# A change to a kernel

A Trainium2 kernel in raw Bass. Each change is traced through the code before it is run; then its result is given, and at the end why.

## The inputs

From the reference program:

~~~python
D_MODEL = 1024
BATCH = 1
SEQ = 1024
DEPTH = 1
HEAD_DIM = 64
A_HEADS = 8
B_HEADS = 8
IDX_HEADS = 8
IDX_DIM = 64
DILATED_PATTERNS = ((128, 1), (512, 4), (2048, 16))
TOPK_MAX = 256
D_A = A_HEADS * HEAD_DIM
D_B = B_HEADS * HEAD_DIM
D_FF = ((8 * D_MODEL + 767) // 768) * 256
ROPE_THETA = 10000.0
RMS_EPS = 1e-6
BLOCK = 128
ATTN_SCALE = HEAD_DIM ** -0.5
IDX_SCALE = (IDX_DIM ** -0.5) * (IDX_HEADS ** -0.5)
IN_SPLITS = (D_A, D_A, D_A, D_B, HEAD_DIM, HEAD_DIM, IDX_HEADS * IDX_DIM, IDX_DIM, IDX_HEADS, D_MODEL, D_MODEL)
IN_OFFSETS = tuple(int(o) for o in np.cumsum(IN_SPLITS)[:-1])
D_IN = int(sum(IN_SPLITS))
MLA_HEADS = 4
MLA_NOPE = 128
MLA_ROPE = 64
MLA_V = 128
Q_LORA = D_MODEL // 4
KV_LORA = D_MODEL // 8
MLA_QK = MLA_NOPE + MLA_ROPE
MLA_WIDTH = MLA_HEADS * MLA_V
DIFF_HEADS = 4
DIFF_D = 64
DIFF_V = 2 * DIFF_D
DIFF_QK_WIDTH = DIFF_HEADS * 2 * DIFF_D
DIFF_WIDTH = DIFF_HEADS * DIFF_V
MIX_WIDTH = MLA_WIDTH + DIFF_WIDTH
D_FF_2 = 4 * D_MODEL
def setup_inputs(seed=0):
    out = dict(first_inputs(seed))
    for name, value in second_inputs(seed + 1).items():
        if name != "x":
            out[name + "_2"] = value
    return out
def setup_inputs(seed=0):
    import zlib
    import numpy as np
    out = dict(_drawn_inputs(seed))
    spreads = {}
    factors = {'norm_mix': 4.861,
     'norm_ffn': 2.951,
     'attn_norm_w_2': 2.816,
     'q_a_norm_w_2': 8.0,
     'kv_a_norm_w_2': 8.0,
     'mla_q_norm_w_2': 8.0,
     'mla_k_norm_w_2': 8.0,
     'diff_q_norm_w_2': 5.674,
     'diff_k_norm_w_2': 6.226,
     'diff_out_norm_w_2': 41.178,
     'mlp_norm_w_2': 9.195}
    for name, (base, spread) in spreads.items():
        noise = np.random.default_rng([zlib.crc32(name.encode()), seed]).standard_normal(out[name].shape)
        drawn = base * np.exp(spread * noise) if base else spread * noise
        out[name] = __import__('jax').numpy.asarray(drawn.astype(out[name].dtype))
    for name, factor in factors.items():
        out[name] = (out[name] * factor).astype(out[name].dtype)
    return out
~~~

## The kernel

This version passes the check below. Parts that the changes do not touch are left out, as marked.

~~~python
from contextlib import ExitStack
import math
import numpy as np
import concourse.bass as bass
from concourse import mybir
F32 = mybir.dt.float32
F32R = mybir.dt.float32r
ACT = mybir.ActivationFunctionType
ALU = mybir.AluOpType
AX = mybir.AxisListType
P = 128
T = 1024
D = 1024
QT = T // P
DC = D // P
HALF = 512
CH = P * DC
HD = 64
TOPK = 256
D_FF = 2816
D_FF2 = 4096
EPS = 1e-6
ATTN_SCALE = HD ** -0.5
IDX_SCALE = (HD ** -0.5) * (8 ** -0.5)
MLA_QK = 192
MLA_SCALE = MLA_QK ** -0.5
LAM_INIT = 0.8 - 0.6 * math.exp(0.0)
MASKED = -1e30
UNREACHABLE = -3e38
TAKEN = -3.4e38
SPAN = 1920
QA, KA, VA, QB, KB, VB, QI, KI, WI, GA, GB = 0, 512, 1024, 1536, 2048, 2112, 2176, 2688, 2752, 2760, 3784
CQ, CKV, KR, DQ, DK, DV = 0, 256, 384, 448, 960, 1472
GAINS = {"mix": (0, 8), "ffn": (8, 8), "final": (16, 8), "attn2": (24, 8), "mlp2": (32, 8), "q_a": (40, 2),
# ... lines 35 to 57 left out
    def __init__(self, sem, known):
        self.sem, self.known, self.count = sem, known, 0
    def mark(self, *key, by=1):
        self.count += by
        self.known[key] = self.count
        return self.sem, by
    def at(self, *key):
        return self.sem, self.known.get(key, 1) if self.known is not None else 1
    def loop(self, *key, total):
        self.known[key] = self.count
        self.count += total
        return self.count - total
    def base(self, *key):
        return self.known.get(key, 0)
def emit(nc, known, a):
    ctx = ExitStack()
    with ctx:
        _emit(nc, ctx, known, a)
def _emit(nc, ctx, known, a):
    base0 = (nc.sbuf_base + 63) // 64 * 64
    def at(name, offset, shape, dt=F32):
        return nc.alloc_sbuf_tensor_at(name, shape, dt, offset=base0 + offset)
    K = 1024
# ... lines 81 to 133 left out
    NB = {"x": X0, "r": R0, "y": X0 + 16 * K}
# ... lines 135 to 141 left out
    dqb = [at(f"dq{s}", G1 + 32 * K + 4 * K * s, [P, T]) for s in range(2)]
    dkb = [at(f"dk{s}", G1 + 40 * K + 4 * K * s, [P, T]) for s in range(2)]
    dvb = [at(f"dv{s}", G1 + 48 * K + 4 * K * s, [P, QT, P]) for s in range(2)]
    dpt = [at(f"dpt{s}", G1 + 56 * K + 2 * K * s, [P, HALF]) for s in range(3)]
    dbias = [at(f"dbias{s}", R0 + 7680 * s, [P, SPAN]) for s in range(2)]
# ... lines 147 to 154 left out
    cll = at("cl_lo", G1 + 44 * K, [P, 3, T], F32R)
    mqn = [at(f"mqn{h}", G2 + 4 * K * h, [P, T]) for h in range(4)]
    mkn = [at(f"mkn{h}", G2 + 16 * K + 4 * K * h, [P, T]) for h in range(4)]
    mqr = [at(f"mqr{p}", G2 + 32 * K + 4 * K * p, [P, T]) for p in range(2)]
    mkr = [at(f"mkr{p}", G2 + 40 * K + 4 * K * p, [P, T]) for p in range(2)]
    mvb = [at(f"mv{h}", G2 + 48 * K + 4 * K * h, [P, QT, P]) for h in range(4)]
    mpt = [at(f"mpt{s}", o, [P, HALF]) for s, o in enumerate((G2, G2 + 2 * K, G2 + 16 * K))]
    sqn = [at(f"sqn{s}", G1 + 16 * K + 4 * K * s, [P, T]) for s in range(2)]
    mrt = at("mrt", G1 + 24 * K, [P, T])
    mvf = at("mv_f", X0 + 28 * K, [P, T])
    sskv = at("ss_kv", G1 + 60 * K, [P, T])
    krz = at("kr_z", G1 + 56 * K, [P, T])
    yst = [at(f"yst{s}", R0 + 4 * K * s, [P, QT, P]) for s in range(2)]
    big = [ctx.enter_context(nc.psum_tensor(f"big{s}", [P, T], F32)) for s in range(2)]
    tbank = [ctx.enter_context(nc.psum_tensor(f"tbank{s}", [P, HALF], F32)) for s in range(2)]
    obank = [ctx.enter_context(nc.psum_tensor(f"obank{s}", [P, HALF], F32)) for s in range(2)]
    def dram(name, shape):
        return nc.dram_tensor(name, shape, F32, kind="Internal").ap()
    x_spill = dram("x_spill", [DC, P, T])
    g_spill = dram("g_spill", [2 * DC, P, T])
    b_row = dram("b_row", [4, 2 * T])
    b_spill = dram("b_spill", [4, P * 2 * T])
    def sig(name):
        return Signal(ctx.enter_context(nc.semaphore(name)), known.setdefault(name, {}))
    w_in_dma = [sig(f"w_loaded{s}") for s in range(2)]
    s_whi, s_wlo = sig("w_hi_done"), sig("w_lo_done")
    s_big = sig("big_done")
    s_rel = sig("big_released")
    s_arel = sig("big_read_act")
    s_tb, s_te = sig("tbank_done"), sig("tbank_read")
    s_o, s_oe = sig("obank_done"), sig("obank_read")
    s_cst = [sig(f"const{n}") for n in range(4)]
    s_xl = [sig(f"x_loaded{s}") for s in range(DC)]
    s_xsp = [sig(f"x_spilled{s}") for s in range(3)]
    s_sp = [sig(f"spilled{s}") for s in range(2)]
    s_bsp = [sig(f"bias_spilled{s}") for s in range(4)]
    s_brep = sig("bias_replicated")
    s_bl = [sig(f"bias_loaded{s}") for s in range(2)]
    s_gsp = [sig(f"gate_spilled{s}") for s in range(2)]
    s_gl = [sig(f"gate_loaded{s}") for s in range(2)]
    s_dup = sig("key_duplicated")
    s_tabl = sig("tables_loaded")
    s_out = [sig(f"out_stored{s}") for s in range(2)]
    s_nh, s_sq = sig("norm_hi"), sig("norm_square")
    s_nl = sig("norm_lo")
    s_ss = sig("squares_summed")
    s_r = sig("r_ready")
    s_dv = sig("dve_step")
    s_rot = sig("rope_added")
    s_swap, s_cos, s_sin = sig("halves_swapped"), sig("cosine_applied"), sig("sine_applied")
    s_cosp = sig("cosine_applied_pool")
    s_tab = sig("tables_scaled")
    s_relu, s_acc = sig("relu_done"), sig("acc_done")
    s_tk = sig("topk_step")
    s_sc, s_ex, s_nrm = sig("scores_shifted"), sig("exp_done"), sig("probs_ready")
    s_gt, s_sg = sig("gate_scaled"), sig("gate_done")
    s_mg, s_mgh, s_mgl = sig("merged"), sig("merged_hi"), sig("merged_lo")
    s_yh, s_yl = sig("y_hi"), sig("y_lo")
    s_mm, s_msq = sig("max_prepared"), sig("head_squares")
    s_hn = sig("head_normed")
    s_ptu = sig("pt_used")
    s_xres, s_fin = sig("x_reloaded"), sig("lambda_ready")
    w_in, w_in2 = a["w_in"][0], a["w_in_2"][0]
    def cols(w, c0, n=P, k0=0, kn=None):
        kn = w.shape[0] if kn is None else kn
        return w[k0:k0 + kn, c0:c0 + n].rearrange("(k p) m -> p k m", p=P)
    def raw(s, k, m, o=0):
        return w_raw[s][:, o:o + k * m].rearrange("p (k m) -> p k m", k=k)
    pieces = {}
    def std(name, w, c0, k0=0, kn=None):
        kn_ = w.shape[0] if kn is None else kn
        pieces[name] = lambda s: [(raw(s, kn_ // P, P), cols(w, c0, P, k0, kn_))]
    def mixed(name, w, parts):
        pieces[name] = lambda s: [(raw(s, DC, P)[:, :, m0:m0 + n], cols(w, c0, n)) for m0, c0, n in parts]
    std("qi0", w_in, QI)
    std("qi1", w_in, QI + P)
    mixed("kiwi", w_in, [(0, KI, HD), (HD, WI, 8)])
    std("qi2", w_in, QI + 2 * P)
    std("qi3", w_in, QI + 3 * P)
    for c in range(4):
        std(f"va{c}", w_in, VA + P * c)
        std(f"qa{c}", w_in, QA + P * c)
        std(f"ka{c}", w_in, KA + P * c)
    for j in range(DC):
        std(f"ga{j}", w_in, GA + P * j)
# ... lines 240 to 262 left out
    std("cq1", w_in2, CQ + P)
    std("ckv", w_in2, CKV)
    mixed("kr", w_in2, [(0, KR, HD), (HD, KR, HD)])
    uq = a["w_uq_2"][0]
    ukv = a["w_ukv_2"][0]
    pieces["uqr"] = lambda s: [(raw(s, 2, 4 * HD)[:, :, HD * h:HD * h + HD], cols(uq, MLA_QK * h + P, HD)) for h in range(4)]
    for h in range(4):
        pieces[f"mh{h}"] = lambda s, h=h: [(raw(s, 2, P), cols(uq, MLA_QK * h)),
                                           (raw(s, 2, P, 2 * P), ukv[:, 2 * P * h:2 * P * h + 2 * P].rearrange("p (k m) -> p k m", k=2))]
    for j in range(DC):
        std(f"out2_{j}", a["w_out_2"][0], P * j)
    for n, (f0, fn) in enumerate(groups2):
        for f in range(fn):
            std(f"up2_{f0 + f}", a["w_up_2"][0], P * (f0 + f))
        for j in range(DC):
            std(f"down2_{n}_{j}", a["w_down_2"][0], P * j, P * f0, P * fn)
    S = []
    add = lambda *x: S.append(x)
    for h in range(4):
        add("biasrow", h)
    for j in range(DC):
        add("xin", j)
    add("rope", "qi0")
    add("ss", "mix")
    add("tables", "b1")
    add("rope", "qi1")
    add("kiwi")
    add("lam")
    add("rope", "qi2")
    add("wi_t")
    add("idx", 0)
    add("rope", "qi3")
    add("idx", 1)
    add("lin", "va0")
    add("idx", 2)
    add("rope", "qa0")
    add("rope", "ka0")
    add("idx", 3)
    add("fill")
    rounds = [(i, r) for i in range(2, QT) for r in range(TOPK // 8)]
    cost = lambda i: 2 * (P * (i + 1) / 960.0 + 0.07)
    left = list(rounds)
    def topk(us):
        n0 = len(rounds) - len(left)
        t = 0.0
        while left and t + cost(left[0][0]) / 2 < us:
            t += cost(left.pop(0)[0])
        n1 = len(rounds) - len(left)
        if n1 > n0:
            add("topk", n0, n1)
    def topk_until(tile):
        n0 = len(rounds) - len(left)
        while left and left[0][0] < tile:
            left.pop(0)
        n1 = len(rounds) - len(left)
        if n1 > n0:
            add("topk", n0, n1)
    a_steps = {c: [("a", c, i, 0) for i in range(QT)] for c in range(4)}
    b_steps = [("b", c, i, 0) for i in range(QT) for c in range(4)]
    def pipeline(steps, filler={}, rest=0.0, before=None, carry=None):
        prev = carry
        for n, s in enumerate(steps):
            if before:
                before(s)
            add("sc", s)
            topk(rest * (s[2] + 1) / 2 + (FILL_TOPK if n in filler and filler[n][0][0] != "v_t" else 0.0) if rest else 0.0)
            add("nm", s)
            if prev:
                add("pv", prev)
            prev = s
            for f in filler.get(n, []):
                add(*f)
        return prev
    A_TOPK, B_TOPK, FILL_TOPK = 0.5, 2.0, 8.5
    add("v_t", "va0")
    carry = None
    gate = iter(range(16))
    for c in range(4):
        filler = {0: [("gate", next(gate))], 1: [("gate", next(gate))]}
        if c < 3:
            filler[2] = [("rope", f"qa{c + 1}")]
            filler[3] = [("rope", f"ka{c + 1}")]
            filler[5] = [("lin", f"va{c + 1}")]
            filler[6] = [("v_t", f"va{c + 1}")]
        carry = pipeline(a_steps[c], filler, A_TOPK, carry=carry)
    add("gate", next(gate))
    topk(FILL_TOPK)
    add("pv", carry)
    add("kbvb")
    topk(4.0)
    for c in range(4):
        add("rope", f"qb{c}")
        topk(8.0 if c < 3 else 2.0)
    add("vb_t")
    masked = set()
    def mask_for(s):
        i = s[2]
        if i not in masked:
            masked.add(i)
            if i >= 2:
                topk_until(i + 1)
                add("mask", i)
    filler = {n: [("gate", j)] for n, j in zip((1, 3, 5, 7, 9, 11, 13), gate)}
    carry = pipeline(b_steps, filler, B_TOPK, before=mask_for)
    add("pv", carry)
    add("ysplit")
    for j in range(DC):
        add("up", j)
    for j in range(DC):
        add("out", j)
    add("ss", "ffn")
    add("mlp1")
    d_steps = {h: [("d", h, g, 0) for g in range(4)] for h in range(4)}
    m_steps = {h: [("m", h, g, 0) for g in range(4)] for h in range(4)}
    add("lin", "dv0")
    add("ss", "final")
    add("ss", "attn2")
    add("lin", "dq0")
    for j in range(DC):
        add("x1", j)
    add("lin", "dk0")
    add("dnorm", "dq", 0)
    add("dnorm", "dk", 0)
    add("dv0")
    add("v_t", "dv0")
    carry = None
    for h in range(4):
        filler = {}
        if h == 3:
            filler[1] = [("donorm", h - 1)]
        if h < 3:
            filler[0] = [("lin", f"dv{h + 1}"), ("lin", f"dq{h + 1}")]
            filler[1] = [("v_t", f"dv{h + 1}")] + ([("donorm", h - 1)] if h else []) + [("lin", f"dk{h + 1}"), ("dnorm", "dq", h + 1)]
            filler[2] = [("dnorm", "dk", h + 1)]
        carry = pipeline(d_steps[h], filler, carry=carry)
    add("pv", carry)
    add("donorm", 3)
    add("lin", "cq0")
    add("tables", "b2")
    add("lin", "cq1")
    add("lin", "ckv")
    add("krope")
    add("ss", "q_a")
    add("ss", "kv_a")
    add("uqr")
    mnorms = [(q, h) for h in range(4) for q in "qk"]
    add("mh", 0)
    add("v_t", "mv0")
    add("mn1", "q", 0)
    add("mn1", "k", 0)
    add("mn2", "q", 0)
    add("mn2", "k", 0)
    add("mh", 1)
    add("v_t", "mv1")
    carry = None
    for h in range(4):
        filler = {}
        if h == 3:
            filler = {0: [("y2split", 4), ("y2split", 5)], 1: [("y2split", 6), ("y2split", 7)],
                      2: [("y2split", 0), ("y2split", 1), ("y2split", 2)]}
        if h < 3:
            filler[0] = [("mn1", "q", h + 1), ("mn2", "q", h + 1)]
            filler[1] = [("mn1", "k", h + 1), ("mn2", "k", h + 1)]
            if h < 2:
                filler[2] = [("mh", h + 2), ("v_t", f"mv{h + 2}")]
        carry = pipeline(m_steps[h], filler, carry=carry)
    add("pv", carry)
    add("y2split", 3)
    for j in range(DC):
# ... lines 432 to 436 left out
    def chunk_of(stage, x):
        if stage in ("rope", "lin"):
            return x[0]
        if stage in ("kiwi", "kbvb", "uqr"):
            return stage
        if stage == "krope":
            return "kr"
        if stage == "gate":
            return f"ga{x[0]}" if x[0] < DC else f"gb{x[0] - DC}"
        if stage in ("up", "mh", "out"):
            return f"{stage}{x[0]}"
        return f"out2_{x[0]}" if stage == "out2" else None
# ... lines 449 to 457 left out
    W = {name: w for w, name in enumerate(order)}
    NW = len(order)
# ... lines 460 to 482 left out
    def keys(st, i):
        return P * (i + 1) if st["causal"] else T
    def tgroups(st):
        last = st["tiles"][1] if st["causal"] else QT - 1
        return [[k for k in (k0, k0 + 1) if k <= last] for k0 in range(0, last + 1, 2)]
# ... lines 488 to 509 left out
    def gst(j):
        return gst_b[j % 2] if j in gates_in_b else gst_a
    def nb_of(key):
        if key in ("q_a", "kv_a"):
            return nb["y"]
        if key == "attn2":
            return nb["f"]
        return nb["x" if key == "mix" else "r"]
    def by_pool(key):
        return key[0][:2] in ("qa", "ka", "qb") and key[0] not in ("qa0", "ka0")
    def cos_of(key):
        return s_cosp if by_pool(key) else s_cos
    def head_norm(which, h):
        n, m = nb["y" if h else "f"], 0 if which == "dq" else 1
        return n["sq"][m], n["rt"] if h else nb["f"]["ss"]
    def ss_of(key):
        return sskv if key == "kv_a" else nb_of(key)["ss"]
    def root_of(key):
        return nb_of(key)["rt"]
    def r_of(key):
        return {"kv_a": rkv, "final": r_fin}.get(key, r_rep)
    def load_bias(sp, h):
        sp.wait_ge(*s_brep.at(3))
        rows = b_spill[h][127:127 + P * (2 * T - 1)].rearrange("(p m) -> p m", p=P)
        sp.dma_start(dbias[h % 2][:, :], rows[:, 0:SPAN]).then_inc(*s_bl[h % 2].mark(h, by=16))
# ... lines 535 to 537 left out
    def _(pe):
        jobs = []
        tn, on, pn = [0], [0], [0]
        def take(key, by):
            n = len(jobs)
            if n >= 2:
                last, reader = jobs[n - 2]
                pe.wait_ge(*reader.at(*last))
            jobs.append((key, by))
            pair[key] = n % 2
            return big[n % 2]
        def passes(out, m, slot, terms):
            total = len(terms)
            for n, (col, hi, lo, ready) in enumerate(terms):
                if ready is not None:
                    pe.wait_ge(*ready)
                for q, (w, x) in enumerate(((w_hi, hi), (w_hi, lo), (w_lo, hi))):
                    for h in range(2):
                        ins = pe.matmul(out[0:m, HALF * h:HALF * h + HALF], w[slot][:, col:col + m],
                                        x[:, HALF * h:HALF * h + HALF], start=(n == 0 and q == 0),
                                        stop=(n == total - 1 and q == 2))
            return ins
        def weight_job(name, key, m, terms, by=s_rel, end=True):
            w = W[name]
            pe.wait_ge(s_wlo.sem, w + 1)
            out = take(key, by)
            passes(out, m, w % 2, terms).then_inc(*s_big.mark(*key))
            if end:
                s_big.known[("w", w)] = s_big.count
        def chunk_terms(xh, xl, n=DC, k0=0, ready=None, col=0):
            return [(col + P * k, xh[:, k0 + k, :], xl[:, k0 + k, :], ready(k) if ready else None) for k in range(n)]
        def full_product(key, by, terms, ready=None):
            out = take(key, by)
            for n, (w, x) in enumerate(terms):
                if ready is not None and n == len(terms) - 1:
                    pe.wait_ge(*ready)
                for h in range(2):
                    ins = pe.matmul(out[:, HALF * h:HALF * h + HALF], w, x[:, HALF * h:HALF * h + HALF],
                                    start=n == 0, stop=n == len(terms) - 1)
            ins.then_inc(*s_big.mark(*key))
        def to_tokens(name, src, r0, m, ready, per_bank):
            pe.wait_ge(*ready)
            for b in range(QT // per_bank):
                if tn[0] >= 2:
                    pe.wait_ge(s_te.sem, tn[0] - 1)
                for q in range(per_bank):
                    i = per_bank * b + q
                    ins = pe.transpose(tbank[tn[0] % 2][:, m * q:m * q + m], src[r0:r0 + m, P * i:P * i + P],
                                       ident[r0:r0 + m, r0:r0 + m])
                ins.then_inc(*s_tb.mark("t", name, b))
                tn[0] += 1
# ... lines 589 to 591 left out
        def once(tag, *waits):
            if tag not in seen:
                seen.add(tag)
                for w in waits:
                    pe.wait_ge(*w)
        for stage, *x in S:
# ... lines 598 to 606 left out
            elif stage == "lam":
                pe.wait_ge(*s_mm.at("lamp"))
                out = take(("lam",), s_arel)
                pe.matmul(out[:, 0:2], ones[0:HD, :], lam_v[:, 4:6], start=True, stop=True).then_inc(*s_big.mark("lam"))
            elif stage == "xin":
                j, = x
# ... lines 613 to 652 left out
            elif stage == "idx":
                c, = x
                pe.wait_ge(*s_rot.at(f"qi{c}"))
                pe.wait_ge(*s_dup.at("kiwi"))
                for hh in range(2):
# ... lines 658 to 692 left out
            elif stage == "pv":
# ... lines 694 to 701 left out
                def transposed(t):
                    if t == 0:
                        for ti in range(2):
                            pe.wait_ge(*s_nrm.at(s, ti))
                    if tn[0] >= 2:
                        pe.wait_ge(s_te.sem, tn[0] - 1)
# ... lines 708 to 714 left out
                def product(t):
                    if t == 0 and on[0] >= 2:
                        pe.wait_ge(s_oe.sem, on[0] - 1)
                    pe.wait_ge(*s_te.at(s, t))
                    out, p = obank[on[0] % 2], st["pt"][pn[0] % 3]
# ... lines 720 to 724 left out
                                                start=kt == 0, stop=kt == last_kt)
                        else:
                            ins = pe.matmul(out[:, 0:2 * P], st["v"](kt, 0), p[:, c:c + 2 * P], start=kt == 0, stop=kt == last_kt)
                    ins.then_inc(*s_ptu.mark(s, t))
                    pn[0] += 1
                for t in range(len(groups)):
                    transposed(t)
                    if t:
                        product(t - 1)
                product(len(groups) - 1)
                s_ptu.known[("end", s)] = s_ptu.count
                on[0] += 1
            elif stage == "up":
                j, = x
                for half, part in enumerate("ab"):
                    weight_job(f"up{j}", ("up", j, part), P,
                               chunk_terms(g2h, g2l, 4, 4 * half, (lambda k: s_yl.at(4 * half + k)) if j == 0 else None,
                                           HALF * half), end=part == "b")
            elif stage == "out":
                j, = x
                weight_job(f"out{j}", ("out", j), P,
                           chunk_terms(g1h, g1l, ready=(lambda k: s_mgl.at("m", k)) if j == 0 else None))
            elif stage == "out2":
                j, = x
                weight_job(f"out2_{j}", ("out2", j), P,
                           [(P * k, g1h[:, k, :], g1l[:, k, :], s_yl.at("y2", k) if j == 0 else None) for k in Y2_ORDER])
            elif stage in ("mlp1", "mlp2"):
                one = stage == "mlp1"
                groups = groups1 if one else groups2
                pe.wait_ge(*s_nl.at("ffn" if one else "mlp2", DC - 1))
                assert len(jobs) % 2 == 1 or True
                for key, by in jobs[-2:]:
                    pe.wait_ge(*by.at(*key))
                for gi, (f0, fn) in enumerate(groups):
                    w0 = W[f"gate{f0}" if one else f"up2_{f0}"]
                    n_up = 2 * fn if one else fn
                    last = gi == len(groups) - 1
                    p0 = len(jobs) % 2
                    b0 = s_big.loop(stage, "up", gi, total=n_up)
                    r0 = s_rel.base(stage, "up", gi)
                    with pe.Fori(0, n_up // 2, 1) as i:
                        for u in range(2):
                            pe.wait_ge(s_wlo.sem, i * 2 + (w0 + u + 1))
                            pe.wait_ge(s_rel.sem, i * 2 + (r0 + u - 1))
                            passes(big[(p0 + u) % 2], P, (w0 + u) % 2, chunk_terms(g2h, g2l)).then_inc(s_big.sem, 1)
                    for n in range(n_up):
                        s_big.known[("w", w0 + n)] = b0 + n + 1
                    jobs.extend([None] * n_up)
                    w1 = w0 + n_up
                    n_down = DC
                    b1 = s_big.loop(stage, "down", gi, total=n_down)
                    r1 = s_rel.base(stage, "down", gi)
                    a1 = s_mgl.base(stage, gi)
                    with pe.Fori(0, n_down // 2, 1) as i:
                        for u in range(2):
                            pe.wait_ge(s_wlo.sem, i * 2 + (w1 + u + 1))
                            pe.wait_ge(s_rel.sem, i * 2 + (r1 + u - 1))
                            ready = (lambda k: (s_mgl.sem, a1 + k + 1) if k >= fn - 2 else None) if u == 0 else (lambda k: None)
                            passes(big[(p0 + u) % 2], P, (w1 + u) % 2, chunk_terms(g1h, g1l, fn, ready=ready)).then_inc(s_big.sem, 1)
                    for n in range(n_down):
                        s_big.known[("w", w1 + n)] = b1 + n + 1
                        if last:
                            s_big.known[(stage, n)] = b1 + n + 1
                    jobs.extend([((stage, n), s_rel) if last else None for n in range(n_down)])
                    for n in range(n_down):
                        if last:
                            pair[(stage, n)] = (p0 + n) % 2
                    pair[(stage, "p0", gi)] = p0
            elif stage == "dnorm":
                which, h = x
                pe.wait_ge(*s_msq.at(which, h))
# ... lines 796 to 824 left out
    def _(act):
        tn, pn, rn = [0], [0], [0]
        pt_log = []
        def split(w):
            if w >= NW:
                return
            act.wait_ge(*w_in_dma[w % 2].at(w))
            if w >= 2:
                act.wait_ge(*s_big.at("w", w - 2))
            act.activation(w_hi[w % 2][:, :], w_raw[w % 2][:, :], ACT.Copy).then_inc(*s_whi.mark(w))
# ... lines 835 to 848 left out
        def read_bank(key, dest, width, free=()):
            act.wait_ge(*s_tb.at(*key))
            for f in free:
                act.wait_ge(*f)
            src = tbank[tn[0] % 2][:, 0:width]
            if len(dest.shape) == 3:
                src = src.rearrange("p (i m) -> p i m", i=dest.shape[1])
            act.activation(dest, src, ACT.Copy).then_inc(*s_te.mark(*key))
            tn[0] += 1
        def root(key, mean, dest, free=(), final=None):
            final = dest if final is None else final
            if rt_log:
                act.wait_ge(*s_r.at(*rt_log[-1]))
            rt_log.append(key)
            act.wait_ge(*s_big.at(*key))
            for f in free:
                act.wait_ge(*f)
            act.activation(dest, big[pair[key]][:, :], ACT.Ln, scale=mean, bias=eps_c[:, :]).then_inc(*s_arel.mark(*key))
            act.wait_ge(*s_arel.at(*key))
            act.activation(final, dest, ACT.Exp, scale=-0.5).then_inc(*s_r.mark(*key))
        def exp_ln_tables():
            act.preload_act_table_set("natural_log_exp_and_others")
        swap_log, rt_log = [], []
        def take_out(key, rows):
            act.wait_ge(*s_big.at(*key))
            if not swap_log:
                act.wait_ge(*s_bsp[3].at(3))
            if swap_log:
                act.wait_ge(*s_swap.at(*swap_log[-1]))
                act.wait_ge(*(s_hn if swap_log[-1] in (("kiwi",), ("kbvb",)) else cos_of(swap_log[-1])).at(*swap_log[-1]))
            act.activation(zb[0:rows, :], big[pair[key]][0:rows, :], ACT.Copy).then_inc(*s_arel.mark(*key))
            swap_log.append(key)
        exps = []
        def exp_next():
            if exps:
                key, p, c = exps.pop(0)
                act.wait_ge(*s_rel.at(*key))
                act.activation(p, p, ACT.Exp, scale=-1.0, bias=mn[:, c:c + 1], accum_out=sm[:, c:c + 1]).then_inc(*s_ex.mark(*key))
        act.wait_ge(*s_mm.at("ones"))
        for stage, *x in S:
# ... lines 889 to 898 left out
            if stage == "gate":
# ... lines 900 to 904 left out
                if j in gates_in_b:
                    act.wait_ge(*s_rot.at("qb3"))
                act.activation(gst(j)[:, :], big[pair[(name,)]][:, :], ACT.Copy).then_inc(*s_arel.mark(name))
            elif stage == "lin" and x[0][:2] == "va":
# ... lines 909 to 928 left out
            elif stage == "ss" and x[0] == "attn2":
                t, u = nb["r"]["sq"]
                act.wait_ge(*s_rel.at("ss", "attn2"))
                act.activation(u[:, :], t[:, :], ACT.Ln, scale=1 / D, bias=eps_c[:, :]).then_inc(*s_arel.mark("ln", "attn2"))
                act.wait_ge(*s_arel.at("ln", "attn2"))
                act.activation(u[:, :], u[:, :], ACT.Exp, scale=-0.5).then_inc(*s_r.mark("ss", "attn2"))
            elif stage == "ss":
                key, = x
# ... lines 937 to 950 left out
            elif stage == "idx":
                c, = x
                for hh in range(2):
                    for i in range(2, QT):
                        key = ("idx", c, hh, i)
                        act.wait_ge(*s_big.at(*key))
                        if rn[0] >= 2:
                            act.wait_ge(s_acc.sem, rn[0] - 1)
                        n = P * (i + 1)
                        act.activation(rel[rn[0] % 2][:, 0:n], big[pair[key]][:, 0:n], ACT.Relu).then_inc(*s_arel.mark(*key))
# ... lines 961 to 981 left out
            elif stage == "ysplit":
                act.wait_ge(*s_oe.at(b_steps[-1]))
                for j in range(DC):
                    act.activation(g2h[:, j, :], ya[:, j, :] if j < 4 else yb[:, j - 4, :], ACT.Copy).then_inc(*s_yh.mark(j))
            elif stage == "y2split":
                j, = x
                act.wait_ge(*(s_oe.at(m_steps[j][-1]) if j < 4 else s_hn.at("do", j - 4)))
                act.wait_ge(*s_hn.at("mk", 3))
                act.activation(g1h[:, j, :], ym[:, j, :] if j < 4 else yd[:, j - 4, :], ACT.Copy).then_inc(*s_yh.mark("y2", j))
# ... lines 991 to 1049 left out
            elif stage == "dnorm":
# ... lines 1051 to 1054 left out
                if h:
                    act.wait_ge(*s_big.at("dnorm", which, h - 1))
                act.activation(sq[:, :], z[:, :], ACT.Square).then_inc(*s_msq.mark(which, h))
                prev = ("dq", h) if which == "dk" else (("do", h - 2) if h >= 2 else ("dk", h - 1))
                root(("dnorm", which, h), 1 / HD, rt[:, :], [s_hn.at(*prev)] if prev[1] >= 0 else [])
            elif stage == "donorm":
                h, = x
                act.wait_ge(*s_oe.at(d_steps[h][-1]))
                if h < 2:
                    act.wait_ge(*s_tb.at("t", f"dv{h + 2}", 1))
                if h:
                    act.wait_ge(*s_big.at("donorm", h - 1))
                act.activation(nb["y"]["ss"][:, :], yd[:, h, :], ACT.Square).then_inc(*s_msq.mark("do", h))
                root(("donorm", h), 1 / P, nb["y"]["rt"][:, :], [s_hn.at("dk", h + 1) if h < 3 else s_hn.at("do", 2)])
            elif stage == "mn1":
                which, h = x
                n = mnorms.index((which, h))
                z = (mqn if which == "q" else mkn)[h]
                act.wait_ge(*s_rel.at("mh", h, which))
                if n >= 2:
                    act.wait_ge(*s_big.at("mn", *mnorms[n - 2]))
                if which == "q" and h % 2 == 0:
                    act.wait_ge(*s_rot.at("uqr", h // 2))
                    act.activation(sqr[h // 2][:, :], mqr[h // 2][:, :], ACT.Square)
                if which == "k" and h == 0:
                    act.wait_ge(*s_rot.at("kr"))
                    act.activation(sqr[2][:, :], krb[:, :], ACT.Square)
                act.activation(sqn[n % 2][:, :], z[:, :], ACT.Square).then_inc(*s_msq.mark(which, h))
            elif stage == "mn2":
                which, h = x
                n = mnorms.index((which, h))
                root(("mn", which, h), 1 / MLA_QK, mrt[:, :],
                     [s_hn.at(*(("m" + mnorms[n - 1][0], mnorms[n - 1][1])))] if n else [])
            if stage == "lin" and x[0] in ("cq0", "cq1", "ckv"):
                n = {"cq0": 0, "cq1": 1, "ckv": 2}[x[0]]
                norm("kv_a" if n == 2 else "q_a", n % 2, cqf[n][:, :], s_rel.at(x[0]), "kv_a" if n == 2 else "q_a",
                     clh[:, n, :], [s_ss.at("q_a", 0)] if n == 2 else [])
    @block.vector
    def _(dve):
        def step(ins, *key):
            ins.then_inc(*s_dv.mark(*key))
            dve.wait_ge(s_dv.sem, s_dv.count)
        rot_log = []
        on = [0]
        def rope(key, z, rows, ready):
            if rot_log:
                dve.wait_ge(*s_rot.at(*rot_log[-1]))
            else:
                for n in range(3):
                    dve.wait_ge(*s_bsp[n].at(n))
            rot_log.append(key)
            if by_pool(key):
                return
            dve.wait_ge(*ready)
            dve.tensor_tensor(rot1[0:rows, :], z[0:rows, :], cosr[0:rows, :], ALU.mult).then_inc(*s_cos.mark(*key))
        def norm_lo(key, j, xj, gain, hi, lo):
            g = GAINS[gain][0] + j
            dve.wait_ge(*s_nh.at(key, j))
            dve.scalar_tensor_tensor(out=lo, in0=xj, scalar=gains[:, g:g + 1], in1=hi.bitcast(F32), op0=ALU.mult,
                                     op1=ALU.subtract).then_inc(*s_nl.mark(key, j))
        def scaled(key, dest, ps, r, *free):
            dve.wait_ge(*s_big.at(*key))
            for f in free:
                dve.wait_ge(*f)
            dve.tensor_tensor(dest, ps, r, ALU.mult).then_inc(*s_rel.mark(*key))
        dve.memset(ones[:, :], 1.0)
        dve.memset(eps_c[:, :], EPS).then_inc(*s_mm.mark("ones"))
        dve.wait_ge(*s_cst[0].at())
        dve.wait_ge(*s_mm.at("ones"))
        acc_seen = set()
        for stage, *x in S:
            if stage == "biasrow":
                h, = x
                if h == 0:
                    dve.tensor_copy(ohr[:, :], oh[:, :])
                    for n in range(4):
                        ins = dve.tensor_scalar(tabf[:, 2 * n:2 * n + 2], ones[0:HD, 0:2], tab[:, n:n + 1], 1.0 / ATTN_SCALE, ALU.mult, ALU.mult)
                    step(ins, "tf")
                    step(dve.tensor_copy(tabh[:, :], tabf[:, :]), "th")
                    dve.tensor_copy(tabr[0:32, :], tabf[0:32, :])
                    dve.tensor_tensor(tabr[32:HD, :], tabf[32:HD, :], tabh[32:HD, :].bitcast(F32),
                                      ALU.subtract).then_inc(*s_mm.mark("tabr"))
                dve.wait_ge(*s_big.at("br", h, 0))
                dve.tensor_copy(brow[h][:, 0:T], big[pair[("br", h, 0)]][0:1, :]).then_inc(*s_rel.mark("br", h, 0))
            elif stage == "lam":
                dve.wait_ge(*s_cst[3].at())
                g = GAINS["dout"][0]
                step(dve.tensor_scalar(gains[:, g:g + 1], gains[:, g:g + 1], 1.0 - LAM_INIT, None, ALU.mult), "gain")
                g, ga, gb = (GAINS[n][0] for n in ("both", "final", "attn2"))
                step(dve.tensor_tensor(gains[:, g:g + DC], gains[:, ga:ga + DC], gains[:, gb:gb + DC], ALU.mult), "gains")
                dve.tensor_tensor(lam_v[:, 4:6], lam_v[:, 0:4:2], lam_v[:, 1:4:2], ALU.mult).then_inc(*s_mm.mark("lamp"))
                dve.wait_ge(*s_arel.at("lam"))
                dve.scalar_tensor_tensor(out=lam_e[:, 2:3], in0=lam_e[:, 1:2], scalar=LAM_INIT, in1=lam_e[:, 0:1],
                                         op0=ALU.subtract, op1=ALU.subtract).then_inc(*s_fin.mark("lam"))
            elif stage == "xin":
                j, = x
                if j == 0:
                    dve.wait_ge(*s_cst[1].at())
                dve.wait_ge(*s_big.at("xin", j))
                if j >= 3:
# ... lines 1155 to 1158 left out
                for i in ([j - 1] if j else []) + ([j] if j == DC - 1 else []):
                    norm_lo("mix", i, xs[i % 3][:, :], "mix", g1h[:, i, :], g1l[:, i, :])
            elif stage == "ss":
                key, = x
                t, u = nb["r"]["sq"]
                if key == "final":
                    dve.wait_ge(*s_r.at("ss", key))
                    step(dve.tensor_tensor(t[:, :], r_fin[:, :], r_fin[:, :], ALU.mult), "r_fin squared")
                elif key == "attn2":
                    dve.wait_ge(*s_big.at("ss", key))
                    dve.tensor_tensor(t[:, :], big[pair[("ss", key)]][:, :], t[:, :], ALU.mult).then_inc(*s_rel.mark("ss", key))
                    dve.wait_ge(*s_r.at("ss", key))
                    step(dve.tensor_tensor(r_rep[:, :], r_fin[:, :], u[:, :], ALU.mult), "r of both")
                else:
                    dve.wait_ge(*s_r.at("ss", key))
            elif stage == "tables":
                dve.wait_ge(*s_tabl.at(x[0]))
# ... lines 1176 to 1215 left out
            elif stage == "krope":
                scaled(("kr",), krz[:, :], big[pair[("kr",)]][:, :], r_rep[:, :])
                dve.wait_ge(*s_rel.at("kr"))
                dve.wait_ge(*s_tabl.at("b2"))
                rope(("kr",), krz, P, s_rel.at("kr"))
            elif stage == "uqr":
                for pr in range(2):
# ... lines 1223 to 1225 left out
                    scaled(("uqr", pr), krz[:, :], big[pair[("uqr", pr)]][:, :], r_rep[:, :])
                    dve.wait_ge(*s_rel.at("uqr", pr))
                    rope(("uqr", pr), krz, P, s_rel.at("uqr", pr))
            elif stage == "mh":
# ... lines 1230 to 1237 left out
            elif stage == "idx":
                c, = x
                dve.wait_ge(*s_te.at("t", "wi", 0))
                for hh in range(2):
                    for i in range(2, QT):
# ... lines 1243 to 1245 left out
                        z = acc[:, acc_at[i]:acc_at[i + 1]]
                        r = rel[s_acc.count % 2][:, 0:P * (i + 1)]
                        dve.wait_ge(*s_arel.at(*key))
                        if h == 0:
                            ins = dve.tensor_scalar(z, r, w, None, ALU.mult)
                        else:
                            dve.wait_ge(*s_acc.at("idx", (h - 1) // 2, (h - 1) % 2, i))
                            ins = dve.scalar_tensor_tensor(out=z, in0=r, scalar=w, in1=z, op0=ALU.mult, op1=ALU.add)
                        ins.then_inc(*s_acc.mark(*key))
            elif stage == "fill":
                dve.wait_ge(*s_cst[2].at())
                dve.wait_ge(s_acc.sem, s_acc.count)
                dve.memset(acc[:, 0:acc_at[2]], 0.0).then_inc(*s_tk.mark("zero"))
                for i in range(2, QT):
                    z = acc[:, acc_at[i + 1] - P:acc_at[i + 1]]
                    dve.tensor_tensor(z, z, causal[:, :], ALU.add).then_inc(*s_tk.mark("fill", i))
                dve.wait_ge(s_tk.sem, s_tk.count)
                for i in range(2):
                    dve.tensor_copy(acc[:, acc_at[i + 1] - P:acc_at[i + 1]], causal[:, :]).then_inc(*s_tk.mark("fill", i))
                dve.wait_ge(s_tk.sem, s_tk.count)
            elif stage == "topk":
                for n in range(x[0], x[1]):
                    i, r = rounds[n]
                    z = acc[:, acc_at[i]:acc_at[i + 1]]
                    dve.max(m8[:, :], z).then_inc(*s_tk.mark("max", n))
                    dve.wait_ge(*s_tk.at("max", n))
                    dve.match_replace(z, m8[:, :], z, TAKEN).then_inc(*s_tk.mark("take", n))
                    dve.wait_ge(*s_tk.at("take", n))
            elif stage == "mask":
                for i in x:
                    z = acc[:, acc_at[i]:acc_at[i + 1]]
                    dve.tensor_scalar(z, z, -3.2e38, MASKED, ALU.is_gt, ALU.mult).then_inc(*s_tk.mark("mask", i))
                dve.wait_ge(s_tk.sem, s_tk.count)
            elif stage == "sc":
                s, = x
                st = step_of(s)
                n = nstep[s]
                maps = st["n_maps"]
                if n >= 2:
                    dve.wait_ge(*s_ptu.at("end", steps[n - 2]))
                if s[0] == "a" and n == 0:
                    dve.wait_ge(*s_cst[2].at())
                if s[0] == "d":
                    dve.wait_ge(*s_bl[s[1] % 2].at(s[1]))
                for ti, i in enumerate(st["tiles"]):
                    for m in range(maps):
                        key = ("sc",) + s + (ti, m)
                        dve.wait_ge(*s_big.at(*key))
                        nk = keys(st, i)
                        p = st["prob"][m][n % 2][:, ti, 0:nk]
                        c = 4 * (n % 2) + 2 * ti + m
                        ps = big[pair[key]][:, 0:nk]
                        if st["bias"] is None:
                            ins = dve.tensor_scalar(p, ps, -st["scale"], 3e38, ALU.mult, ALU.min, accum_out=mn[:, c:c + 1])
                        else:
                            ins = dve.tensor_tensor_reduce(p, ps, st["bias"](i), -st["scale"], 3e38, ALU.add, ALU.min,
                                                           mn[:, c:c + 1])
                        ins.then_inc(*s_rel.mark(*key))
            elif stage == "nm":
                s, = x
                st = step_of(s)
                n = nstep[s]
                maps = st["n_maps"]
                for ti, i in enumerate(st["tiles"]):
                    nk = keys(st, i)
                    c = 4 * (n % 2) + 2 * ti
                    p0 = st["prob"][0][n % 2][:, ti, 0:nk]
                    dve.wait_ge(*s_ex.at("sc", *s, ti, maps - 1))
                    step(dve.reciprocal(rc[:, c:c + maps], sm[:, c:c + maps]), "rc", s, ti)
                    if maps == 1:
                        dve.tensor_scalar(p0, p0, rc[:, c:c + 1], None, ALU.mult).then_inc(*s_nrm.mark(s, ti))
                    else:
                        p1 = st["prob"][1][n % 2][:, ti, 0:nk]
                        step(dve.tensor_scalar(rc[:, c + 1:c + 2], rc[:, c + 1:c + 2], lam_e[:, 2:3], None, ALU.mult), "rl", s, ti)
                        step(dve.tensor_scalar(p1, p1, rc[:, c + 1:c + 2], None, ALU.mult), "p1", s, ti)
                        dve.scalar_tensor_tensor(out=p0, in0=p0, scalar=rc[:, c:c + 1], in1=p1, op0=ALU.mult,
                                                 op1=ALU.add).then_inc(*s_nrm.mark(s, ti))
            elif stage == "pv":
                s, = x
                st = step_of(s)
                dve.wait_ge(*s_ptu.at("end", s))
                if st["heads"]:
                    for ti in range(2):
                        r = slice(HD * ti, HD * ti + HD)
                        ins = dve.tensor_copy(st["y"][r, :], obank[(on[0] + ti) % 2][r, 0:P])
                    ins.then_inc(*s_oe.mark(s))
                else:
                    dve.tensor_copy(st["y"], obank[on[0] % 2][:, 0:2 * P]).then_inc(*s_oe.mark(s))
                on[0] += 1
            elif stage in ("ysplit", "y2split"):
# ... lines 1336 to 1359 left out
            elif stage in ("mlp1", "mlp2"):
                one = stage == "mlp1"
                for gi, (f0, fn) in enumerate(groups1 if one else groups2):
# ... lines 1363 to 1368 left out
                    if one:
                        with dve.Fori(0, fn, 1) as i:
# ... lines 1371 to 1373 left out
                            dve.wait_ge(s_big.sem, i * 2 + (b0 + 2))
                            dve.wait_ge(s_rot.sem, i + (q0 + 1))
                            dve.wait_ge(s_mgl.sem, i + a0)
                            dve.tensor_tensor(tact[:, :], big[1 - p0][:, :], tsil[:, :], ALU.mult).then_inc(s_rel.sem, 1)
# ... lines 1378 to 1450 left out
    def _(pool):
        def split(w):
            if w >= NW:
                return
            s = w % 2
            pool.wait_ge(s_whi.sem, w + 1)
            pool.tensor_tensor(w_lo[s][:, :], w_raw[s][:, :], w_hi[s][:, :].bitcast(F32), ALU.subtract).then_inc(*s_wlo.mark(w))
        def add_squares(key, j):
            if key in ("ffn", "mlp2") and j == DC - 1:
                return
            n = nb_of(key)
            pool.wait_ge(*s_sq.at(key, j))
            sq = n["sq"][j % 2][:, :]
            if j == 0:
                ins = pool.tensor_copy(ss_of(key)[:, :], sq)
            else:
                pool.wait_ge(*s_ss.at(key, j - 1))
                ins = pool.tensor_tensor(ss_of(key)[:, :], ss_of(key)[:, :], sq, ALU.add)
            ins.then_inc(*s_ss.mark(key, j))
        def rope_add(key, dest, rows, free):
            pool.wait_ge(*s_swap.at(*key))
            if by_pool(key):
                pool.wait_ge(s_rot.sem, s_rot.count)
            if by_pool(key):
                pool.tensor_tensor(rot1[0:rows, :], zb[0:rows, :], cosr[0:rows, :], ALU.mult).then_inc(*s_cosp.mark(*key))
            pool.wait_ge(*cos_of(key).at(*key))
            pool.tensor_tensor(rot2[0:rows, :], rot2[0:rows, :], sinr[0:rows, :], ALU.mult).then_inc(*s_sin.mark(*key))
            pool.wait_ge(*s_sin.at(*key))
            for f in free:
                pool.wait_ge(*f)
            pool.tensor_tensor(dest[0:rows, :], rot1[0:rows, :], rot2[0:rows, :], ALU.add).then_inc(*s_rot.mark(*key))
        for stage, *x in S:
            if chunk_of(stage, x):
# ... lines 1484 to 1514 left out
            elif stage in ("mlp1", "mlp2"):
                one = stage == "mlp1"
                for gi, (f0, fn) in enumerate(groups1 if one else groups2):
# ... lines 1518 to 1525 left out
                    with pool.Fori(0, n_up // 2, 1) as i:
                        for u in range(2):
# ... lines 1528 to 1531 left out
                            if one and u == 0:
                                pool.wait_ge(s_sg.sem, i + (g0 + 1))
                                pool.tensor_tensor(tsil[:, :], tsil[:, :], r_rep[:, :], ALU.mult).then_inc(s_rot.sem, 1)
                            elif one:
                                pool.wait_ge(s_mgh.sem, i + (h0 + 1))
# ... lines 1537 to 1558 left out
    def _(sp):
        def load(w):
            if w >= NW:
                return
            if w >= 2:
                sp.wait_ge(s_wlo.sem, w - 1)
            w_in_dma[w % 2].known[("before", w)] = w_in_dma[w % 2].count
            for dst, src in pieces[order[w]](w % 2):
                sp.dma_start(dst, src).then_inc(*w_in_dma[w % 2].mark(w, by=16))
        def column(name, col, rows, src, n=1, done=s_cst[3]):
            sp.dma_start(gains[rows[0]:rows[1], col:col + n], src, allow_slow_non_contiguous=True).then_inc(*done.mark(by=16))
        swap_log = []
        def swap(key, z, rows, ready):
            sp.wait_ge(*ready)
            if swap_log:
                sp.wait_ge(*s_rot.at(*swap_log[-1]))
            else:
                sp.wait_ge(*s_bsp[2].at(2))
            for b in range(0, rows, 32):
                e = b + 32 if b % HD == 0 else b - 32
                sp.dma_start(rot2[b:b + 32, :], z[e:e + 32, :]).then_inc(*s_swap.mark(*key, by=16))
            swap_log.append(key)
        def x_tile(j):
            sp.dma_start(xt[j][:, :, :], a["x"][0].rearrange("(i p) d -> p i d", p=P)[:, :, P * j:P * j + P]).then_inc(
                *s_xl[j].mark("xin", j, by=16))
# ... lines 1584 to 1592 left out
        for n, v in enumerate(("lambda_q1_2", "lambda_k1_2", "lambda_q2_2", "lambda_k2_2")):
            sp.dma_start(lam_v[:, n:n + 1], a[v].rearrange("a d -> d a"), allow_slow_non_contiguous=True).then_inc(*s_cst[3].mark(by=16))
        for name, v in (("ffn", "norm_ffn"), ("final", "norm_final"), ("attn2", "attn_norm_w_2"),
                        ("mlp2", "mlp_norm_w_2"), ("q_a", "q_a_norm_w_2"), ("kv_a", "kv_a_norm_w_2"), ("dout", "diff_out_norm_w_2")):
# ... lines 1597 to 1610 left out
        for stage, *x in S:
# ... lines 1612 to 1636 left out
            elif stage in ("kiwi", "kbvb"):
                buf = kib if stage == "kiwi" else kbb
                sp.wait_ge(*s_rot.at(stage))
                sp.dma_start(buf[HD:P, :], buf[0:HD, :]).then_inc(*s_dup.mark(stage, by=16))
            elif stage == "gate":
# ... lines 1642 to 1701 left out
            elif stage == "pv" and x[0][0] == "d" and x[0][2] == 3 and x[0][1] < 2:
                h = x[0][1]
                sp.wait_ge(*s_rel.at("sc", *d_steps[h][-1], 1, 1))
                load_bias(sp, h + 2)
            elif stage == "tables" and x[0] == "b2":
                sp.wait_ge(*s_rel.at("sc", *d_steps[3][-1], 1, 1))
                for t, n in ((cosr, "cos_t"), (sinr, "sin_t")):
                    sp.dma_start(t[:, :], a[n]).then_inc(*s_tabl.mark("b2", by=16))
            elif stage == "y2split" and x[0] == Y2_ORDER[-1]:
                sp.wait_ge(*s_yl.at("y2", Y2_ORDER[-1]))
# ... lines 1712 to 1721 left out
_INS = ["x", "norm_mix", "w_in", "w_up_a", "w_up_b", "w_out", "norm_ffn", "w_gate", "w_up", "w_down", "norm_final",
# ... lines 1723 to 1725 left out
def kernel(**inputs):
# ... lines 1727 to 1731 left out
    for _ in range(2):
        nc = _bacc.Bacc("TRN2", target_bir_lowering=False, num_devices=1)
        a = {n: nc.dram_tensor(f"in_{n}", v.shape, F32, kind="ExternalInput").ap() for n, v in arrays.items()}
        a["out"] = nc.dram_tensor("out_0", (1, T, D), F32, kind="ExternalOutput").ap()
# ... lines 1736 to 1739 left out
~~~

## The check

Each version is built for the chip and then run in the instruction-level simulator with its race detector on. The run must end, and the outputs must be finite and agree with the reference within bounds. A version can fail by a data race, a semaphore race, a deadlock, NaN or inf, wrong values, a read of memory that it has not written, or a refusal by the build. The simulator fills memory that was never written with NaN and refuses most reads of bytes that still belong to an earlier tile.

## Change 1, to the kernel above

~~~diff
--- before.py
+++ after.py
@@ -404,6 +404,35 @@
     add("krope")
     add("ss", "q_a")
     add("ss", "kv_a")
+    mnorms = [(q, h) for h in range(4) for q in "qk"]
+    add("mh", 0)
+    add("uqr")
+    add("mh", 1)
+    add("v_t", "mv0")
+    add("mn1", "q", 0)
+    add("mn1", "k", 0)
+    add("mn2", "q", 0)
+    add("mn2", "k", 0)
+    add("v_t", "mv1")
+    carry = None
+    for h in range(4):
+        filler = {}
+        if h == 3:
+            filler[1] = [("donorm", h - 1)]
+        if h < 3:
+            filler[0] = [("lin", f"dv{h + 1}"), ("lin", f"dq{h + 1}")]
+            filler[1] = [("v_t", f"dv{h + 1}")] + ([("donorm", h - 1)] if h else []) + [("lin", f"dk{h + 1}"), ("dnorm", "dq", h + 1)]
+            filler[2] = [("dnorm", "dk", h + 1)]
+        carry = pipeline(d_steps[h], filler, carry=carry)
+    add("pv", carry)
+    add("donorm", 3)
+    add("lin", "cq0")
+    add("tables", "b2")
+    add("lin", "cq1")
+    add("lin", "ckv")
+    add("krope")
+    add("ss", "q_a")
+    add("ss", "kv_a")
     add("uqr")
     mnorms = [(q, h) for h in range(4) for q in "qk"]
     add("mh", 0)
~~~

### Trace

1. The diff has one hunk, inside the construction of the schedule list S. After `add("ss", "kv_a")` it inserts `mnorms`, `mh 0`, `uqr`, `mh 1`, `v_t mv0`, the `mn1`/`mn2` pair for head 0 and `v_t mv1`. It then inserts a second copy of the `for h in range(4)` loop over `d_steps`, with its `lin`, `v_t`, `dnorm` and `donorm` fillers. A second copy of `pv`, `donorm 3`, `lin cq0`, `tables b2`, `lin cq1`, `lin ckv`, `krope` and both `ss` stages follows. The old tail from `uqr` onward stays. No buffer, bank or semaphore declaration changes; every engine walks the longer S, so all semaphores keyed by those stages are touched.

2. Which keys now occur twice? The first d loop emits `("sc", ("d", h, g, 0))` for h = 0..3 and g = 0..3, which is 16 steps. The inserted loop emits the same 16 tuples, since `d_steps` is built once. Also doubled are `lin dv1..dv3`, `dq1..dq3`, `dk1..dk3`, `dnorm` for heads 1..3, `donorm` 2 and 3 (0 and 1 too, through the h = 1 and h = 2 fillers), `cq0`, `cq1`, `ckv`, `krope`, both `ss`, `uqr`, `mh 0`, `mh 1`, `v_t mv0` and `mv1`, and head 0's norms. Not doubled are `dv0`, `dq0`, `dk0` and their `dnorm` stages.

3. What does a repeated key mean to a Signal? `mark` runs `self.count += by` and then `self.known[key] = self.count`, so a second mark of a key replaces the first value. `at` returns `self.known.get(key, 1)`. The kernel is emitted twice (`for _ in range(2)`), and `_emit` obtains its dictionaries through `known.setdefault(name, {})`. Pass 1 therefore leaves the count of the last occurrence under each key.

4. Does pass 2 wait on the first or the last occurrence? Engine blocks are emitted one after another, tensor first. For `s_big`, the tensor block marks everything before the vector block asks, so the vector block sees the last occurrence in either pass. For `s_rel`, which the vector block marks, the tensor block in pass 2 reads what pass 1 left, again the last occurrence. A wait at the first occurrence of a doubled key therefore targets the second occurrence's count.

5. Does this bite before the inserted stages are reached? Walk to the first doubled stage in S. After `mlp1` come `lin dv0`, `ss final`, `ss attn2`, `lin dq0`, the `x1` stages, `lin dk0`, `dnorm dq 0`, `dnorm dk 0`, `dv0` and `v_t dv0`. Their own keys stay single. The next stage is `("sc", ("d", 0, 0, 0))`, which is doubled.

6. Take the vector engine there. Key `("sc", "d", 0, 0, 0, 0, 0)` is awaited by `dve.wait_ge(*s_big.at(*key))`. Let B be the value of `s_big` that the first occurrence's first job gives. The head-0 `nm` lines use two maps, and `tiles` has two entries by the `ti` 0 and 1 uses, so each step gives 4 score jobs. The 16 steps give 64 jobs, and the `lin`, `dnorm`, `donorm`, `cq`, `mh`, `uqr` and norm jobs between the copies add more. The recorded value is at least B + 64 instead of B.

7. Can the tensor engine reach B + 64 without the vector engine? Every full-bank job outside the MLP loops goes through `take`: `if n >= 2: last, reader = jobs[n - 2]` and `pe.wait_ge(*reader.at(*last))`. Only `big0` and `big1` exist. The score job code is partly left out, but the vector block marks `s_rel` at the score key, and ACT's `exp_next` waits on `s_rel` at that same key, so the reader of a score bank is the vector engine. Two jobs after the first score job, the tensor engine waits on `s_rel` at key `(d,0,0,0,0,0)`, whose recorded value also comes from the second copy.

8. Close the cycle. The vector engine stands at the `s_big` wait until the second copy's scores are done. The tensor engine, after at most two score jobs, stands until the vector engine has released the second copy's first score. The vector engine's instructions go in order, so it cannot reach that release. Both values lie beyond the two waits, and neither engine can advance.

9. Would an unseen detail of key construction rescue this? The vector line prints `key = ("sc",) + s + (ti, m)`, with no occurrence counter. The vector engine even has an earlier wait in this stage: `n = nstep[s]` with `dve.wait_ge(*s_ptu.at("end", steps[n - 2]))`. The construction of `nstep` is left out. If it covers every `sc` stage by a dictionary, n is the later index, and `steps[n - 2]` is `("d", 3, 2, 0)`, whose `end` count lies in the future. If it drops repeats, n is unchanged, and step 6 still holds.

10. Weights as a second check. `W = {name: w for w, name in enumerate(order)}` gives a repeated name its last index if `order` repeats names. Then `pe.wait_ge(s_wlo.sem, w + 1)` for the first `lin dv1` would wait for a later chunk, while ACT's `split` needs `s_big.at("w", w - 2)` from earlier chunks. If `order` drops repeats, `s_big.known[("w", w)]` is overwritten by the second job, and the split of w + 2 waits for that. Either form also stops. The lines that build `order` are left out, so it cannot be excluded that an assertion there objects first; none is printed.

11. Could a race or wrong value come first? The overwritten counts in `known` only raise wait targets at first occurrences, and a higher target orders at least as much. Raw counter waits such as `s_te.sem, tn[0] - 1` follow emission order and are unaffected there. The second copy itself would have trouble: `load_bias` for h + 2 fires only at `pv` with `x[0][1] < 2`, so heads 0 and 1 would meet the other heads' bias in `dbias`. The doubled `pair[key]` could name the wrong bank at a first read. Both lie behind the first stalled wait.

12. New operands: none are introduced, so engine legality is untouched and no memory grows.

13. Weighing: the stop at the first `("sc", ("d", 0, 0, 0))` is certain on every schedule, because the wait values are fixed at emission and each side needs the other's later work. The bias and bank faults come later and are not reached. A builder assertion over the left-out tables is the only printed-side uncertainty. The forecast is a hang between the tensor and vector engines.

Verdict before the run: it deadlocks (chance of passing: 2 in 100).

### Result

The version deadlocked.

~~~text
DeadlockException: Deadlock detected!
simulate(): machine quiescent with 41 timeline(s) still parked — deadlock:
  core 0 I-13288: parked on SemWait { wait: SyncWait { sync_type: semaphore, id: 105, ant_name: Some("big_released"), wait_mode: sem_ge_imm, wait_value: Some(322), wait_reg: None }, receive_overhead_ns: 8 }
  core 0 I-17468: parked on SemWait { wait: SyncWait { sync_type: semaphore, id: 171, ant_name: Some("pt_used"), wait_mode: sem_ge_imm, wait_value: Some(284), wait_reg: None }, receive_overhead_ns: 11 }
  core 0 I-19751: parked on SemWait { wait: SyncWait { sync_type: semaphore, id: 102, ant_name: Some("w_hi_done"), wait_mode: sem_ge_imm, wait_value: Some(143), wait_reg: None }, receive_overhead_ns: 35 }
[cut]
~~~

## Trying a fix

Steps 3 to 9 found it: the inserted stages repeat keys, so early waits hold later counts. big_released 322 fits step 7 and pt_used 284 likely fits step 9; w_hi_done 143 is the pool split of chunk 142. The other parked lines are cut. Each stage must occur once.

~~~diff
--- before.py
+++ after.py
@@ -419,33 +419,4 @@
         filler = {}
         if h == 3:
-            filler[1] = [("donorm", h - 1)]
-        if h < 3:
-            filler[0] = [("lin", f"dv{h + 1}"), ("lin", f"dq{h + 1}")]
-            filler[1] = [("v_t", f"dv{h + 1}")] + ([("donorm", h - 1)] if h else []) + [("lin", f"dk{h + 1}"), ("dnorm", "dq", h + 1)]
-            filler[2] = [("dnorm", "dk", h + 1)]
-        carry = pipeline(d_steps[h], filler, carry=carry)
-    add("pv", carry)
-    add("donorm", 3)
-    add("lin", "cq0")
-    add("tables", "b2")
-    add("lin", "cq1")
-    add("lin", "ckv")
-    add("krope")
-    add("ss", "q_a")
-    add("ss", "kv_a")
-    add("uqr")
-    mnorms = [(q, h) for h in range(4) for q in "qk"]
-    add("mh", 0)
-    add("v_t", "mv0")
-    add("mn1", "q", 0)
-    add("mn1", "k", 0)
-    add("mn2", "q", 0)
-    add("mn2", "k", 0)
-    add("mh", 1)
-    add("v_t", "mv1")
-    carry = None
-    for h in range(4):
-        filler = {}
-        if h == 3:
             filler = {0: [("y2split", 4), ("y2split", 5)], 1: [("y2split", 6), ("y2split", 7)],
                       2: [("y2split", 0), ("y2split", 1), ("y2split", 2)]}
~~~

Each schedule stage now occurs once, so no recorded count belongs to a second copy, and the new order of mh 0, uqr, mh 1 and the transposes stays. The risk is that order itself: mh 1 comes before v_t mv0 although both heads share mvf, and mh 0 comes before uqr, whose left-out lines may hold a readiness wait. A left-out wait on the transposes should guard mvf. The balance is slightly favourable. Chance of passing: 55 in 100.

The patched version failed with a data race.

~~~text
RaceCondition: Single-core race (core 0)
WRITE(mprob0_171) without proper synchronization with prior op READ(sin_r_78) which is Pool instruction #303, but this WRITE is only synchronized with Pool instructions through #302.
Prior Instruction I-17095 :  PL TensorTensor wait:S[cosine_applied]>=11 out=[dt.float32@rot2_80_set:[[1024, 128], [1, 1024]]] in=[dt.float32@rot2_80_set:[[1024, 128], [1, 1024]], dt.float32@sin_r_78_set:[[1024, 128], [1, 1024]]] op=AluOpType.mult  update:S[sine_applied]++1
[cut]
~~~

### A second try, on top of the first

The first fault is gone: the deadlock no longer shows, and the run reaches a race that the new order brings about. The Pool `rope_add` reads `sinr` in its sine product, and the vector `sc` stage writes a probability buffer; by the message, mprob0_171 is written where sin_r_78 was read. Pool instruction #303 is unordered with that write; #302 is ordered. Likely #302 is the add of ("uqr", 0), for which ACT waits in `mn1`, and #303 the sine product of ("uqr", 1), for which `mn1` waits only at head 2. With `uqr` before `mh 0`, later weight splits likely carried this order; `uqr` after `mh 0` loses it. The message is cut. The vector engine needs a wait on that second rotation before its first m score write; this keeps the order.

~~~diff
--- before.py
+++ after.py
@@ -1288,4 +1288,6 @@
                 if s[0] == "d":
                     dve.wait_ge(*s_bl[s[1] % 2].at(s[1]))
+                if s == m_steps[0][0]:
+                    dve.wait_ge(*s_rot.at("uqr", 1))
                 for ti, i in enumerate(st["tiles"]):
                     for m in range(maps):
~~~

The Pool add of ("uqr", 1) waits for its sine product, so its `s_rot` count covers #303 and the last reads of rot1 and rot2 too. The vector engine has issued that rotation's cosine product long before the first m score, so the wait closes no cycle. A further race on another buffer that relied on the old order could remain, but mh and the head 0 norms passed before the reported write, which favours a pass. Chance of passing: 72 in 100.

The patched version passed the check.

The run confirms that the wait cures the race and that the reordered tail passes in the simulator (not run on a chip). The wait also covers the Pool add after the sine product, which the reported race did not ask for. That later weight splits carried the old order was a guess that rests on left-out lines; no run settles it.

## Why change 1 failed

Two rules decide the runs. The first comes from the code: `mark` runs `self.known[key] = self.count`, so of two marks the later count stays, and a wait on another block's key asks for second-copy work. Before the change each of these stages occurred once.

The second is that, with no barrier between them, an instruction is ordered with another engine's work only as far as its engine's waits reach. `mn1` for head 0 waits for `s_rot.at("uqr", 0)`, which says nothing of the second rotation. The reported sine product waits for `cosine_applied` 11, likely that of ("uqr", 1) if the left-out stages call `rope` for `kiwi` and `kbvb` once each. It still reads `sinr` where the vector engine puts m probabilities. In the old order `uqr` came before `mh 0`, and something there, likely in left-out lines, held the write back. The patch names the rotation itself.

The waits that deadlocked are immediates in the program, so a chip would hang too (not run there).

The trace in hindsight. The forecast was right. Steps 3 to 8 decided it: 16 steps of 4 score jobs give 64, so a first-copy wait asks for at least B + 64. Where the vector engine stands depends on `nstep`, which is left out. Step 8 puts it at `s_big`; the printed `pt_used` wait likely favours the earlier wait offered in step 9. The last sentence of step 4 is too wide: a wait on a key that the same block has just marked, such as `act.wait_ge(*s_arel.at(*key))` in `root`, gets the first occurrence's count. The waits of steps 6 to 8 are on another block's marks, so the forecast does not suffer. Step 10 rested on the unprinted `order`, and its "Either form also stops" is a guess. The result settles that no builder assertion objected first. The trace looked for trouble in the repeated stages and not in the new order of `uqr` and `mh 0`, where the first try met a race on `sinr`. The bias fault of step 11 was never reached; the patched version runs the d steps once and does not have it.

To carry over. When a schedule edit repeats stages whose waits are looked up by name, check whether the second mark overwrites the first, then ask whether the first occurrence's wait can be met before the second is issued. When it also moves stages, ask which buffer reuse was ordered only by the old sequence.
